# A change to a kernel

A Trainium2 kernel in raw Bass. Each change is traced through the code before it is run; then its result is given, and at the end why.

## The inputs

From the reference program:

~~~python
D_MODEL = 1024
BATCH = 1
SEQ = 128
DEPTH = 2
DEC_BATCH = 1
DEC_SEQ = 512
PAST_LEN = 128
GRID_W = 64
MIX_WIDTH = D_MODEL
CONV_CH = D_MODEL // 4
HYENA_CH = D_MODEL // 4
FOURIER_CH = D_MODEL // 4
HEAD_DIM = 64
N_Q_HEADS = (D_MODEL // 4) // HEAD_DIM
N_KV_HEADS = N_Q_HEADS // 2
Q_PER_KV = N_Q_HEADS // N_KV_HEADS
ATT_CH = N_Q_HEADS * HEAD_DIM
IN_COLS = 2 * CONV_CH + 3 * HYENA_CH + FOURIER_CH + (N_Q_HEADS + 2 * N_KV_HEADS) * HEAD_DIM
CONV_WIDTH = 31
SHORT_WIDTH = 3
HYENA_ORDER = 2
HYENA_EMB = 33
HYENA_FFN = 64
HYENA_DECAY_TARGET = 1e-2
HYENA_FAST_PCT = 0.3
HYENA_SLOW_PCT = 1.5
HYENA_SHIFT = 0.05
WINDOW = 128
ATT_BLOCK = 128
ROPE_BASE = 10000.0
N_GROUPS = 4
EXPERTS_PER_GROUP = 8
N_EXPERTS = N_GROUPS * EXPERTS_PER_GROUP
TOP_K = 2
D_EXPERT = 256
MOE_BLOCK = 256
N_MOD = 6
EPS = 1e-6
NEG_INF = -1e30
kernel_name = "hybrid_prefix_diffusion_trunk_step"
~~~

The reference program's inputs, by name, type and shape:

~~~text
x_prompt: float32 [1, 128, 1024]
x_sample: float32 [1, 512, 1024]
cache_k: float32 [1, 2, 128, 2, 64]
cache_v: float32 [1, 2, 128, 2, 64]
c: float32 [1, 1024]
c_ctx: float32 [1024]
ada_w: float32 [2, 1024, 6144]
ada_b: float32 [2, 6144]
norm1_g: float32 [2, 1024]
norm2_g: float32 [2, 1024]
w_in: float32 [2, 1024, 2048]
conv_dw_w: float32 [2, 31, 256]
conv_dw_b: float32 [2, 256]
conv_ln_g: float32 [2, 256]
conv_ln_b: float32 [2, 256]
hy_short_w: float32 [2, 3, 768]
hy_short_b: float32 [2, 768]
hy_fw1: float32 [2, 33, 64]
hy_fb1: float32 [2, 64]
hy_freq1: float32 [2, 64]
hy_fw2: float32 [2, 64, 64]
hy_fb2: float32 [2, 64]
hy_freq2: float32 [2, 64]
hy_fw3: float32 [2, 64, 1024]
hy_fb3: float32 [2, 1024]
hy_d: float32 [2, 2, 256]
attn_sink: float32 [2, 4]
w_out: float32 [2, 1024, 1024]
router_coarse_w: float32 [2, 1024, 4]
router_coarse_b: float32 [2, 4]
router_fine_w: float32 [2, 1024, 32]
router_fine_b: float32 [2, 32]
exp_gate: float32 [2, 32, 1024, 256]
exp_up: float32 [2, 32, 1024, 256]
exp_down: float32 [2, 32, 256, 1024]
norm_f_g: float32 [1024]
~~~

## The kernel

This version passes the check below. Parts that the changes do not touch are left out, as marked.

~~~python
import numpy as np
import concourse.bass as bass
from concourse import mybir
from contextlib import ExitStack
F32 = mybir.dt.float32
I32 = mybir.dt.int32
U32 = mybir.dt.uint32
ALU = mybir.AluOpType
ACT = mybir.ActivationFunctionType
AX = mybir.AxisListType
P = 128
D = 1024
KC = D // P
LS, LP = 512, 128
T = LS + LP
NT = T // P
DEPTH = 2
CH = 256
TAPS = 31
# ... lines 20 to 24 left out
NG, EPG, NE, FE = 4, 8, 32, 256
TOPK = 2
SLOTS = 2
# ... lines 28 to 33 left out
NOVER = (T * TOPK - 1) // BR
NBLK = -(-(NE + NOVER) // SLOTS) * SLOTS
NSTAT = NE - 2 * SLOTS
UNIT = 2 * D
# ... lines 38 to 43 left out
def constants():
# ... lines 45 to 61 left out
    c["mix_s"] = f(tile_rows(np.concatenate([np.cos(g), np.sin(g)], axis=1) / np.sqrt(LS * CH)))
# ... lines 63 to 67 left out
    lo, hi = np.log(1e-2) / 1.5, np.log(1e-2) / 0.3
# ... lines 69 to 89 left out
def trunk(nc, io, out):
    ctx = ExitStack()
    with ctx:
# ... lines 93 to 96 left out
        def at(base, off, *dims):
            n = int(np.prod(dims))
            v = base[:, off:off + n]
            if len(dims) == 1:
                return v
            names = "abcde"[:len(dims)]
            return v.rearrange("p (" + " ".join(names) + ") -> p " + " ".join(names),
                               **{x: d for x, d in zip(names[1:], dims[1:])})
        X = sb("X", [P, NT, D])
        hT = sb("hT", [P, KC, T])
        yT = sb("yT", [P, KC, T])
        ring = sb("ring", [P, 6, UNIT])
        fwd_s = sb("fwd_s", [P, 4, LS])
        inv_s = sb("inv_s", [P, 4, LS])
        mix_s = sb("mix_s", [P, 4, LS])
# ... lines 112 to 212 left out
        units = [ring[:, i, :] for i in range(6)] + [v.rearrange("p q t -> p (q t)") for v in (inv_s, mix_s, fwd_s)] \
            + [hflat[:, i * UNIT:(i + 1) * UNIT] for i in range(2)]
        gu_units = [[(0, 1), (3, 4), (6, 7)], [(0, 1), (3, 4), (6, 7), (9, 10)]]
# ... lines 216 to 221 left out
        ohs = at(work, 6144, 2 * NT, P)
# ... lines 223 to 241 left out
        before = kept(NT + 1, NE)
# ... lines 243 to 249 left out
        over = rt(NE)
# ... lines 251 to 259 left out
        ohw = rt(2 * NT, NBLK + SLOTS)
# ... lines 261 to 268 left out
        wsl = sb("wsl", [P, 2, NBLK + SLOTS])
# ... lines 270 to 272 left out
        ps = ctx.enter_context(nc.psum_tensor("ps", [P, 8, 512], F32))
# ... lines 274 to 281 left out
        tab_in = sem("tab_in")
# ... lines 283 to 287 left out
        w_full = [sem(f"w_full{b}") for b in range(4)]
        a_full = [sem(f"a_full{b}") for b in range(2)]
        a_used = sem("a_used")
# ... lines 291 to 298 left out
        st_dg = sem("st_dg")
# ... lines 300 to 302 left out
        h_act = sem("h_act")
        h_dve = sem("h_dve")
        cv_mm = sem("cv_mm")
        cv_sig = sem("cv_sig")
        cv_glu = sem("cv_glu")
        cv_tap = sem("cv_tap")
# ... lines 309 to 362 left out
        hy_zn = sem("hy_zn")
# ... lines 364 to 387 left out
        g_mm = sem("g_mm")
# ... lines 389 to 419 left out
        y_fin = sem("y_fin")
        per_layer = {s.num: n for s, n in (
# ... lines 422 to 428 stand in the diff
            (at_t, 20), (at_te, 20), (at_pv, 5), (at_o, 20), (yd_ok, 5),
            (hy_lay, 3), (hy_phase, 2), (hy_sine, 2), (hy_f, 10), (hy_raw, 10), (hy_abs, 10), (hy_eo, 10), (hy_norm, 2),
            (hy_rn, 2), (hy_k, 6), (hy_es, 4), (hy_kd, 4), (hy_ke, 2), (hy_sum, 14), (k_out, 32), (k_in, 32),
            (hy_u, 7), (hy_u1, 7), (hy_uc, 7), (hy_zt, 4), (hy_z, 4), (hy_dz, 4), (hy_fz, 10), (hy_ez, 4),
            (hy_y, 6), (hy_inv, 4), (hy_zn, 4),
# ... lines 434 to 436 left out
            (xg_in[0], 8 * NSTAT), (xg_in[1], 8 * NSTAT), (y_out[0], 8 * NSTAT - 16), (y_out[1], 8 * NSTAT - 16),
            (xt_mm, NSTAT), (xe_ok, NSTAT), (g_mm, NSTAT), (sg_ok, NSTAT), (hm_ok, NSTAT), (ht_mm, NSTAT),
            (he_ok, NSTAT), (y_mm, NSTAT), (ye_ok, NSTAT - 1),
            *((s, 16) for s in yc_in), (ro_wm, 1), (yc_half, 16), (yc_sum, 5), (x_new, 5))}
        def nth(l, s, n):
            return per_layer[s.num] * l + n
# ... lines 443 to 451 stand in the diff
            return n % len(gu_units[l])
        def dn_slot(l, n):
            return n % len(dn_units[l])
        def gu_sem(l, n):
            return w_full[gu_slot(l, n)]
        def dn_sem(l, n):
            return (wd_full + a_full[:1])[dn_slot(l, n)]
        def gu_count(l, n):
            q = gu_slot(l, n)
            return w_count(l, OUT_U + q) + 32 * uses(l, gu_units, q, n + 1)
        def dn_count(l, n):
# ... lines 463 to 477 stand in the diff
                return p - 1
            before_ = [n for n in range(p) if apos[n] == apos[p]]
            return before_[-1] + 1 if before_ else 0
        def norm_event(l, n, t):
            return 10 * l + 5 * n + t
# ... lines 483 to 489 left out
        def filter_parameters(eng, l):
            for dst, src in (
# ... lines 492 to 500 left out
                eng.dma_start(dst, src).then_inc(fpar_in, 16)
        @block.sync
        def _(sp):
            def table(dst, name, done):
                full = dst[:, :] if len(dst.shape) == 2 else dst[:, :, :]
                sp.dma_start(full, io["c_" + name]).then_inc(done, 16)
            def ada_piece(p):
                l, b, k = p // 24, p % 24 // 8, p % 8
                if a_free(p):
                    sp.wait_ge(a_used, a_free(p))
                sp.dma_start(abuf(p, UNIT), io["ada_w"][l].rearrange("(p k) n -> p k n", k=KC)[:, k, UNIT * b:UNIT * (b + 1)]) \
                    .then_inc(a_sem(p), 16)
            def in_unit(l, j):
# ... lines 514 to 530 stand in the diff
                else:
                    sp.wait_ge(hy_u, nth(l, hy_u, 2 * j + 1))
                if j == 3:
                    w = io["w_out"][l][3 * CH:4 * CH, :].rearrange("(g r d) n -> g d r n", g=2, r=2)
                    for g in range(2):
                        sp.dma_start(wbuf(OUT_U + j, 2, D)[g * HD:(g + 1) * HD], w[g]).then_inc(w_full[j % 4], 16)
                    return
                w = io["w_out"][l].rearrange("(i p) n -> p i n", p=P)
                sp.dma_start(wbuf(OUT_U + j, 2, D), w[:, 2 * j:2 * j + 2, :]).then_inc(w_full[j % 4], 16)
# ... lines 540 to 542 left out
            def half_turns(l):
                sp.wait_ge(at_ev, nth(l, at_ev, 6))
                sp.wait_ge(cv_glu, nth(l, cv_glu, 2))
# ... lines 546 to 551 left out
            def gate_rows(l, dst):
                sp.wait_ge(gate_out, nth(l, gate_out, 32))
                src = G_dram[l, 0].rearrange("(a g) h c -> a (g h c)", a=1).to_broadcast([P, 2 * D])
                sp.dma_start(dst.rearrange("p g d -> p (g d)"), src).then_inc(gate_in, 16)
            table(feat, "feat", const_in)
            table(sq, "sq", const_in)
            sp.dma_start(X[:, 0:4, :], io["x_sample"][0].rearrange("(t p) d -> p t d", p=P)).then_inc(x_in, 16)
            sp.dma_start(X[:, 4, :], io["x_prompt"][0]).then_inc(x_in, 16)
            for dst, name in ((win, "win"), (fwd_s, "fwd_s"), (fwd_p, "fwd_p")):
                table(dst, name, win_in)
            for p in range(8):
                ada_piece(p)
            for l in range(DEPTH):
                if l == 0:
                    in_unit(l, 0)
                    in_unit(l, 1)
                    for dst, name in ((mix_p, "mix_p"), (mix_c, "mix_c"), (mix_s, "mix_s")):
# ... lines 569 to 579 stand in the diff
                    for p in range(8, 18):
                        ada_piece(p)
                    sp.wait_ge(hy_kd, 4)
# ... lines 583 to 588 stand in the diff
                in_unit(l, 6)
                if l == 0:
                    ada_piece(23)
                ada_piece(24 + 16 * l)
                half_turns(l)
                in_unit(l, 7)
                out_unit(l, 0)
                sp.wait_ge(fo_a, nth(l, fo_a, 4))
                ada_piece(25 + 16 * l)
# ... lines 598 to 603 left out
                ada_piece(26 + 16 * l)
                ada_piece(27 + 16 * l)
                sp.wait_ge(hy_y, nth(l, hy_y, 3))
                spectra(l, 1)
                for p in range(28, 32):
                    ada_piece(p + 16 * l)
                sp.wait_ge(hy_y, nth(l, hy_y, 6))
                gate_rows(l, g1b)
                def gate_up_in(n, e, done):
                    g, u_ = gu_units[l][gu_slot(l, n)]
                    sp.dma_start(units[g], gate[e]).then_inc(done, 16)
                    sp.dma_start(units[u_], up[e]).then_inc(done, 16)
                def down_in(n, e, done):
                    sp.dma_start(units[dn_units[l][dn_slot(l, n)]], down[e]).then_inc(done, 16)
                def gate_up_next(n):
                    gate_up_in(n, l * NE + n, gu_sem(l, n) if n < NSTAT else d_wg[n % SLOTS])
                def down_next(n):
                    down_in(n, l * NE + n, dn_sem(l, n) if n < NSTAT else d_wd[n % SLOTS])
# ... lines 622 to 624 left out
                ahead_g, ahead_d = len(gu_units[l]), len(dn_units[l])
                sp.wait_ge(hy_inv, nth(l, hy_inv, 4))
                sp.wait_ge(a_used, 32 + 16 * l)
# ... lines 628 to 633 stand in the diff
                gates_out(l, 1)
                gate_up_next(1)
# ... lines 636 to 644 left out
                turns = sp.value_load(nturn[0:1, 0:1], min_val=SLOTS, max_val=(NBLK - NSTAT) // SLOTS)
                for n in range(NSTAT + SLOTS - ahead_d):
                    if n + ahead_d == NSTAT and l > 0:
                        sp.wait_ge(over_clear, l)
                    if n + ahead_g < NSTAT + SLOTS:
                        sp.wait_ge(g_mm, nth(l, g_mm, n + 1))
# ... lines 651 to 656 stand in the diff
                        sp.wait_ge(d_g, j * SLOTS + (s - 1))
                        gate_up_in(NSTAT + s, l * NE + e, d_wg[s])
                        sp.wait_ge(d_y, j * SLOTS + (s - 1))
                        down_in(NSTAT + s, l * NE + e, d_wd[s])
                if l + 1 == DEPTH:
                    sp.dma_start(nfb, io["norm_f_g"].rearrange("(a d) -> a d", a=1).to_broadcast([P, D])).then_inc(tab_in, 16)
# ... lines 663 to 668 left out
                for t in range(NT):
                    if t == 0:
                        sp.dma_start(ycomb[0][:, 0, :], yrow[0][:, 0:D]).then_inc(yc_half, 16)
# ... lines 672 to 684 stand in the diff
                    sp.sem_inc(over_clear)
            for t in range(NT):
                sp.wait_ge(y_fin, t + 1)
                dst = out["y_sample"][0, t * P:(t + 1) * P, :] if t < 4 else out["y_prompt"][0]
                sp.dma_start(dst, X[:, t, :]).then_inc(out_st, 16)
# ... lines 690 to 692 left out
        def _(pool):
            def parameters(l):
                for dst, src in (
                        (prm[0:TAPS, :], io["conv_dw_w"][l]),
# ... lines 697 to 707 left out
                    pool.dma_start(dst, src).then_inc(par_in, 16)
# ... lines 709 to 746 left out
            pool.wait_ge(h_act, NT)
            pool.wait_ge(h_dve, NT)
# ... lines 749 to 753 left out
            for l in range(DEPTH):
# ... lines 755 to 767 left out
                if l + 1 < DEPTH:
                    pool.wait_ge(kv_out, 32 * (l + 1))
                    pool.wait_ge(hy_zn, nth(l, hy_zn, 4))
# ... lines 771 to 804 left out
                with pool.Fori(0, turns) as j:
                    for s in range(SLOTS):
# ... lines 807 to 811 left out
                        pool.tensor_copy(icol[:, s, 1:2], tabs[:, 1, bass.ds(j * SLOTS + (s + NSTAT), 1)]).then_inc(d_ic, 1)
# ... lines 813 to 831 left out
        def _(pe):
            mm = nc.tensor.matmul
            tr = nc.tensor.transpose
            def ada(p):
                l, b, k = p // 24, p % 24 // 8, p % 8
                if k == 0 and p:
                    pe.wait_ge(row_ev, 3 * l + b)
                    pe.wait_ge(mods_ok, nth(l, mods_ok, (0, 3, 5)[b]))
                pe.wait_ge(a_sem(p), a_count(p))
                w = abuf(p, UNIT)
                for g in range(4):
                    last = mm(ps[32 * g:32 * g + 32, 5, :], c_act[:, k, :], w[:, 512 * g:512 * g + 512],
                              start=(k == 0), stop=(k == KC - 1))
                last.then_inc(a_used, 1)
# ... lines 846 to 910 left out
            def columns_of_x(l, n, t, banks):
                e = norm_event(l, n, t)
                pe.wait_ge(xn_ok, e + 1)
                rows = ycomb[t][:, 1, :] if l and n == 0 else xn[t % 2]
                for q in range(2):
                    for i in range(4):
                        k, dst = 4 * q + i, ps[:, banks[q], i * P:(i + 1) * P]
                        last = tr(dst, rows[:, k * P:(k + 1) * P], ident)
                    last.then_inc(n_mm, 1)
# ... lines 920 to 922 left out
            ada(0)
# ... lines 924 to 928 left out
            for t in range(2):
                columns_of_x(0, 0, t, ((0, 1), (2, 3))[t % 2])
            ada(1)
# ... lines 932 to 934 left out
            for t in range(2, NT):
                pe.wait_ge(h_act, t - 1)
                pe.wait_ge(h_dve, t - 1)
                columns_of_x(0, 0, t, ((0, 1), (2, 3))[t % 2])
                filter_rows(0, 0, t)
                ada(t)
            for p in range(5, KC):
                ada(p)
# ... lines 943 to 982 stand in the diff
                w = wbuf(FOUR_U, KC, CH)
                pe.wait_ge(cv_glu, nth(l, cv_glu, 2))
                for t in range(NT):
                    for k in range(KC):
                        last = mm(ps[:, t, 0:CH], hT[:, k, of_tile(t)], w[:, k, :], start=(k == 0), stop=(k == KC - 1))
# ... lines 988 to 990 left out
                    elif l == 0:
                        ada(15 + t)
                pe.wait_ge(tab_in, 112 + 32 * l)
                pe.wait_ge(par_ev, 3 * (l + 1))
                pe.wait_ge(fo_xe, nth(l, fo_xe, 5))
                for c in range(2):
                    for e in range(2):
                        for t in range(2):
                            last = mm(ps[:, (6, 7, 0, 3)[2 * c + e], :], fX[:, 2 * e + t, c:CH:2], mix_s[:, 2 * e + t, :],
                                      start=(t == 0), stop=(t == 1))
                        last.then_inc(fo_a, 1)
                        if l == 0:
                            ada(20 + 2 * c + e)
                for c in range(2):
                    mm(ps[:, 1 + c, 0:CH], fX[:, 4, c:CH:2], mix_p[:, 0, :], start=True, stop=True).then_inc(fo_a, 1)
                pe.wait_ge(w_full[3], w_count(l, ATT_U))
                pe.wait_ge(w_full[0], w_count(l, ATT_U + 1))
                wa = [wbuf(ATT_U + h, 4, 512) for h in range(2)]
# ... lines 1009 to 1036 left out
                pe.wait_ge(cv_tap, nth(l, cv_tap, 2 * TAPS))
# ... lines 1038 to 1042 left out
                for j in range(3):
                    pe.wait_ge(w_full[(HY_U + j) % 4], w_count(l, HY_U + j))
# ... lines 1045 to 1067 left out
                def scores(i, m):
                    if i > 0:
                        pe.wait_ge(at_exp, nth(l, at_exp, 4 * (i - 1) + m + 3))
                    lo, hi = max(i - 1, 0), min(i + 2, 4)
# ... lines 1072 to 1079 left out
                    if i < 4:
                        for g in range(2):
                            p0 = HD * g
                            mm(ps[:, 2 * g + m, P:P + (hi - lo) * P], qrope[p0:p0 + HD, m, i * P:(i + 1) * P],
                               krope[p0:p0 + HD, lo * P:hi * P], start=True, stop=True).then_inc(at_s, 1)
# ... lines 1085 to 1088 left out
                for i in range(NT):
                    lo, hi = max(i - 1, 0), min(i + 2, 4)
# ... lines 1091 to 1118 left out
                for o in range(2):
                    for c in range(2):
                        if o:
                            pe.wait_ge(hy_zn, nth(l, hy_zn, c + 1))
# ... lines 1123 to 1154 left out
                pe.wait_ge(hy_zn, nth(l, hy_zn, 4))
                pe.wait_ge(ya_ok, nth(l, ya_ok, 4))
                for j in range(4):
                    pe.wait_ge(w_full[j], w_count(l, OUT_U + j))
                wo = [wbuf(OUT_U + j, 2, D) for j in range(4)]
                def router(t):
                    e = norm_event(l, 1, t)
                    pe.wait_ge(h_act, e + 1)
                    pe.wait_ge(h_dve, e + 1)
                    if t == EARLY:
                        pe.wait_ge(ro_lg, nth(l, ro_lg, 1))
                    for k in range(KC):
                        last = mm(ps[:, 1, 36 * t:36 * t + 36], hT[:, k, t * P:(t + 1) * P], wr[:, k, :],
                                  start=(k == 0), stop=(k == KC - 1))
                    last.then_inc(ro_mm, 1)
                def rows_of_h(t):
                    for q in range(2):
                        for i in range(4):
                            last = tr(ps[:, 2 + q, i * P:(i + 1) * P], hT[:, 4 * q + i, t * P:(t + 1) * P], ident)
# ... lines 1174 to 1177 left out
                for t in range(NT):
                    for h in range(2):
# ... lines 1180 to 1182 left out
                        for k in range(KC):
                            last = mm(ps[:, (4, 6, 7, 0)[n % 4], :], yT[:, k, t * P:(t + 1) * P],
                                      wo[k // 2][:, k % 2, h * HALF:(h + 1) * HALF], start=(k == 0), stop=(k == KC - 1))
                            if k == KC - 1:
# ... lines 1187 to 1192 stand in the diff
                            elif l == 0:
                                pe.wait_ge(mods_ok, nth(1, mods_ok, 3))
                            columns_of_x(l, 1, t - 1, (2, 3))
# ... lines 1196 to 1198 left out
                columns_of_x(l, 1, NT - 1, (7, 0))
# ... lines 1200 to 1208 left out
                for n in range(2 * NT):
                    pe.wait_ge(ro_1h, nth(l, ro_1h, n + 1))
                    last = mm(ps[:, 7, 0:NBLK + SLOTS], ohs[:, n, :], ohb[:, n, :], start=(n == 0), stop=(n == 2 * NT - 1))
                last.then_inc(ro_tm, 1)
# ... lines 1213 to 1222 stand in the diff
                def rows_in(s):
                    for k in range(4):
                        last = tr(ps[:, 0, k * P:(k + 1) * P], xg[:, s, k * P:(k + 1) * P], ident)
                    return last
                def gate_up(s, n):
                    w = [units[i].rearrange("p (k f) -> p k f", k=KC) for i in gu_units[l][gu_slot(l, n)]]
# ... lines 1229 to 1238 left out
                def down(s, n):
                    wd = units[dn_units[l][dn_slot(l, n)]].rearrange("p (k d) -> p k d", k=2)
# ... lines 1241 to 1248 left out
                for n in range(NSTAT):
# ... lines 1250 to 1252 left out
                    gate_up(s, n).then_inc(g_mm, 1)
# ... lines 1254 to 1287 left out
                with pe.Fori(0, turns) as j:
                    for s in range(SLOTS):
# ... lines 1290 to 1292 left out
                        gate_up(s, NSTAT + s).then_inc(d_g, 1)
# ... lines 1294 to 1304 left out
                        down(s, NSTAT + s).then_inc(d_y, 1)
                pe.wait_ge(d_ye, turns * SLOTS + 1)
                if l + 1 < DEPTH:
# ... lines 1308 to 1321 stand in the diff
            def scaled_rows(l, n, t):
                act.wait_ge(st_dg, norm_event(l, n, t) + 1)
                rows = ycomb[t][:, 1, :] if l and n == 0 else xn[t % 2]
                A(rows, X[:, t, :], ACT.Copy, scale=stat[:, 2, n, t:t + 1]).then_inc(xn_ok, 1)
            def statistics(l, n, t, out_):
                e = norm_event(l, n, t)
# ... lines 1328 to 1330 left out
            def modulate(l, n, t, bank):
                e = norm_event(l, n, t)
                g = 0 if t < 4 else 1
                act.wait_ge(n_mm, 2 * e + 1)
                for i in range(4):
                    last = A(hT[:, i, t * P:(t + 1) * P], ps[:, bank, i * P:(i + 1) * P], ACT.Identity,
                             scale=gain[:, l, n, i, g:g + 1], bias=mods[:, l, 2 * n, i, g:g + 1])
                last.then_inc(h_act, 1)
            def ada_rows(l, b):
                act.wait_ge(a_used, 24 * l + 8 * b + 8)
# ... lines 1341 to 1374 left out
            def raw_rows(t):
                act.wait_ge(n_mm, 2 * t + 1)
                A(hT[:, 0:4, t * P:(t + 1) * P], ps[:, (0, 2)[t % 2], :].rearrange("p (k t) -> p k t", k=4), ACT.Copy).then_inc(h_act, 1)
# ... lines 1378 to 1399 left out
            act.wait_ge(h_act, NT)
            act.wait_ge(h_dve, NT)
            for k in range(KC):
                A(hT[:, k, 0:LS], hT[:, k, 0:LS], ACT.Identity, scale=gain[:, 0, 0, k, 0:1],
# ... lines 1404 to 1407 left out
            for l in range(DEPTH):
                for c in range(2):
# ... lines 1410 to 1412 left out
                    elif l == 0:
# ... lines 1414 to 1417 left out
                    act.wait_ge(cv_mm, nth(l, cv_mm, 2 * c + 1))
                    A(sig[:, c, 0:LS], ps[:, 2 + c, :], ACT.Sigmoid).then_inc(cv_sig, 1)
                if l == 0:
# ... lines 1421 to 1427 stand in the diff
                for t in range(NT):
                    act.wait_ge(fo_x, nth(l, fo_x, t + 1))
# ... lines 1430 to 1526 left out
                for t in range(NT):
                    act.wait_ge(x_mid, nth(l, x_mid, 4 * t + 4))
                    if t >= 2:
                        act.wait_ge(n_mm, 2 * norm_event(l, 1, t - 2) + 2)
# ... lines 1531 to 1543 left out
                if l + 1 < DEPTH:
                    act.wait_ge(hy_zn, nth(l, hy_zn, 4))
# ... lines 1546 to 1554 left out
                for n in range(NSTAT):
                    s = n % SLOTS
                    act.wait_ge(g_mm, nth(l, g_mm, n + 1))
# ... lines 1558 to 1566 left out
                    if l + 1 < DEPTH:
                        if n == 3:
                            filter_sine(l + 1, 0)
                        elif n == 5:
                            filter_sine(l + 1, 1)
                        elif 6 <= n < 6 + NT:
                            filter_abs(l + 1, 0, n - 6)
                        elif n in (12, 13):
                            filter_even(l + 1, 0, n - 12)
                        elif n == 14:
                            filter_store(l + 1, 0)
                        elif 15 <= n < 15 + NT:
                            filter_abs(l + 1, 1, n - 15)
                        elif n in (20, 21):
                            filter_even(l + 1, 1, n - 20)
                        elif n == 22:
# ... lines 1583 to 1587 left out
                        act.wait_ge(d_xt, j * SLOTS + (s + 2))
                        rows_out(1 - s).then_inc(d_xe, 1)
# ... lines 1590 to 1603 stand in the diff
            chain = [0]
            def step(ins):
                chain[0] += 1
                ins.then_inc(dchain, 1)
                dve.wait_ge(dchain, chain[0])
# ... lines 1609 to 1612 left out
            def root(l, n, t):
                e = norm_event(l, n, t)
                dve.wait_ge(st_rt, e + 1)
                return V.reciprocal(stat[:, 2, n, t:t + 1], stat[:, 1, n, t:t + 1])
            def modulate(l, n, t, bank):
                e = norm_event(l, n, t)
                g = 0 if t < 4 else 1
                dve.wait_ge(n_mm, 2 * e + 2)
                for i in range(4):
                    last = V.tensor_scalar(hT[:, 4 + i, t * P:(t + 1) * P], ps[:, bank, i * P:(i + 1) * P],
                                           gain[:, l, n, 4 + i, g:g + 1], mods[:, l, 2 * n, 4 + i, g:g + 1], ALU.mult, ALU.add)
                last.then_inc(h_dve, 1)
# ... lines 1625 to 1630 left out
            def gate_row(l, b):
                r0 = 0 if b == 1 else 64
                dve.wait_ge(a_used, 24 * l + 8 * b + 8)
# ... lines 1634 to 1699 left out
            def raw_rows(t):
                dve.wait_ge(n_mm, 2 * t + 2)
                V.tensor_copy(hT[:, 4:8, t * P:(t + 1) * P], ps[:, (1, 3)[t % 2], :].rearrange("p (k t) -> p k t", k=4)) \
                    .then_inc(h_dve, 1)
            dve.wait_ge(const_in, 32)
            filter_sine(0, 0)
            for t in range(NT):
                root(0, 0, t).then_inc(st_dg, 1)
# ... lines 1708 to 1724 left out
            for l in range(DEPTH):
# ... lines 1726 to 1736 left out
                for c in range(2):
                    dve.wait_ge(cv_sig, nth(l, cv_sig, c + 1))
                    dve.wait_ge(cv_mm, nth(l, cv_mm, 2 * c + 2))
                    V.tensor_tensor(glu[:, c, PAD:PAD + LS], ps[:, c, :], sig[:, c, 0:LS], ALU.mult)
                dve.wait_ge(cv_sig, nth(l, cv_sig, 3))
                for c in range(2):
                    V.tensor_tensor(glu[:, c, 2 * PAD + LS:2 * PAD + T], ps[:, 4, c * P:(c + 1) * P], sig[:, c, LS:T],
                                    ALU.mult).then_inc(cv_glu, 1)
                if l == 0:
                    small_parameters(0)
                dve.wait_ge(cv_glu, nth(l, cv_glu, 2))
                dve.wait_ge(par_ev, 3 * (l + 1))
                for j in range(TAPS):
                    if j == 3 or j == 18 and l == 0:
                        conditioning(l, 1 if j == 3 else 2)
                    for c in range(2):
                        if j == 0:
                            V.tensor_scalar(acc[:, c, :], glu[:, c, j:j + CONV], prmT[:, c, j:j + 1],
                                            prmT[:, c, R_DWB:R_DWB + 1], ALU.mult, ALU.add).then_inc(cv_tap, 1)
                        else:
                            dve.wait_ge(cv_tap, nth(l, cv_tap, 2 * j + c - 1))
                            V.scalar_tensor_tensor(out=acc[:, c, :], in0=glu[:, c, j:j + CONV], scalar=prmT[:, c, j:j + 1],
                                                   in1=acc[:, c, :], op0=ALU.mult, op1=ALU.add).then_inc(cv_tap, 1)
                dve.wait_ge(tab_in, 112)
                dve.wait_ge(at_rot, nth(l, at_rot, 64))
                dve.wait_ge(cv_tap, nth(l, cv_tap, 2 * TAPS))
# ... lines 1763 to 1826 left out
                for o in range(2):
# ... lines 1828 to 1859 left out
                    for c in range(2):
# ... lines 1861 to 1867 left out
                        V.tensor_tensor(u[c], u[c], u[2 + 2 * o + c], ALU.mult).then_inc(hy_zn, 1)
# ... lines 1869 to 1918 left out
                for t in range(NT):
# ... lines 1920 to 1929 left out
                    root(l, 1, t).then_inc(st_dg, 1)
# ... lines 1931 to 1969 left out
                for n in range(2 * NT):
                    V.tensor_scalar(ohb[:, n, :], iota[:, 0:NBLK + SLOTS], bk[:, n:n + 1], iota[:, P + n:P + n + 1],
                                    ALU.is_equal, ALU.mult)
                    V.tensor_scalar(ohs[:, n, :], iota[:, 0:P], sr[:, n:n + 1], None, ALU.is_equal).then_inc(ro_1h, 1)
                dve.wait_ge(ro_1h, nth(l, ro_1h, 2 * NT))
                V.scalar_tensor_tensor(out=ohw[:, :, :], in0=ohb[:, :, :], scalar=0.0,
                                       in1=bc(wgt_[:, :, :].rearrange("p q t -> p (q t)"), NBLK + SLOTS),
                                       op0=ALU.is_gt, op1=ALU.mult).then_inc(ro_w, 1)
                eover = ebt[:, 0:NBLK - NE, :]
                step(V.tensor_tensor(eover, row(cum[:, :], NBLK - NE), bc(iota[:, 0:NBLK - NE], NE), ALU.is_le))
                step(V.tensor_reduce(ebf[:, :], eover, AX.X, ALU.add))
                V.tensor_copy(ebi[:, 0:NE], iota[:, 0:NE])
                V.tensor_scalar(ebi[:, NE:NBLK], ebf[:, :], float(NE - 1), None, ALU.min)
                step(V.tensor_scalar(nturn[:, 1:2], cum[:, NE - 1:NE], float(NE - NSTAT + 1), None, ALU.add))
# ... lines 1984 to 1986 left out
                slots = ps[:, 7, 0:NBLK + SLOTS]
# ... lines 1988 to 1990 left out
                step(V.tensor_scalar(tabi[:, 0, :], tabi[:, 1, :], 1, 1, ALU.arith_shift_right, ALU.logical_shift_left))
                step(V.tensor_scalar(tabi[:, 1, :], tabi[:, 1, :], 1, None, ALU.logical_shift_left))
# ... lines 1993 to 1999 stand in the diff
                    step(V.scalar_tensor_tensor(out=geff[:, s, :], in0=g2h[:, 0, :], scalar=columns[:, 0:1], in1=geff[:, s, :],
                                                op0=ALU.mult, op1=ALU.add))
                turns = dve.value_load(nturn[0:1, 0:1], min_val=SLOTS, max_val=(NBLK - NSTAT) // SLOTS)
                for n in range(NSTAT):
                    s = n % SLOTS
                    slot_gates(s, wsl[:, :, n])
# ... lines 2006 to 2009 left out
                    if n + 1 == NSTAT and l > 0:
# ... lines 2011 to 2014 left out
                    V.tensor_tensor(ye[:, s, :], ps[:, 3, :], geff[:, s, :], ALU.mult) \
                        .then_inc(ye_ok if n + 1 < NSTAT else d_ye, 1)
                    if l + 1 < DEPTH:
                        if n == 2:
                            filter_sine(l + 1, 0)
                        elif n == 4:
                            filter_sine(l + 1, 1)
                        elif 6 <= n < 6 + NT:
# ... lines 2023 to 2037 left out
                with dve.Fori(0, turns) as j:
                    for s in range(SLOTS):
                        i = j * SLOTS + (s + 1)
                        V.tensor_copy(wcol[:, s, :], wsl[:, :, bass.ds(j * SLOTS + (s + NSTAT), 1)]).then_inc(d_gf, 1)
# ... lines 2042 to 2060 left out
                for t in range(NT + 2):
                    if t < NT:
# ... lines 2063 to 2074 stand in the diff
                        V.scalar_tensor_tensor(out=X[:, i, :], in0=X[:, i, :], scalar=stat[:, 2, 0, i:i + 1], in1=nfb,
                                               op0=ALU.mult, op1=ALU.mult).then_inc(y_fin, 1)
                    if l + 1 == DEPTH and 1 <= t <= NT:
                        step(root(DEPTH, 0, t - 1))
                    if t < NT:
                        if t == 0:
# ... lines 2081 to 2086 stand in the diff
          "exp_down norm_f_g").split()
OUTPUTS = {"y_prompt": (1, LP, D), "y_sample": (1, LS, D), "state_k": (1, DEPTH, LP, 2, HD),
# ... lines 2089 to 2104 left out
~~~

## The check

Each version is built for the chip and then run in the instruction-level simulator with its race detector on. The run must end, and the outputs must be finite and agree with the reference within bounds. A version can fail by a data race, a semaphore race, a deadlock, NaN or inf, wrong values, a read of memory that it has not written, or a refusal by the build. The simulator fills memory that was never written with NaN and refuses most reads of bytes that still belong to an earlier tile.

## Change 1, to the kernel above

~~~diff
--- before.py
+++ after.py
@@ -422,7 +422,7 @@
             (a_used, 24), (row_ev, 3), (ada_t, 3), (mods_ok, 8), (par_ev, 3),
             (fpar_in, 128), (par_in, 224),
             (st_sq, 10), (st_rt, 10), (st_dg, 10), (n_mm, 20), (h_act, 10), (h_dve, 10),
-            (cv_mm, 4), (cv_sig, 3), (cv_glu, 2), (cv_tap, 2 * TAPS),
+            (cv_mm, 5), (cv_sig, 3), (cv_glu, 2), (cv_tap, 2 * TAPS),
             (ln_mm, 1), (ln_ctr, 2), (ln_sq, 2), (ln_var, 1), (ln_rt, 2), (ln_out, 2), (ya_ok, 4),
             (fo_x, 5), (fo_xe, 5), (fo_a, 6), (fo_ae, 6), (fo_ac, 4), (fo_be, 2), (fo_b, 2), (yc_ok, 2),
             (at_mm, 5), (at_ev, 8), (at_rot, 64), (at_rope, 3), (kv_out, 32), (at_s, 20), (at_max, 5), (at_exp, 20),
@@ -443,9 +443,10 @@
         CONV_U, FOUR_U, ATT_U, HY_U, OUT_U = 0, 2, 3, 5, 8
         def wbuf(j, *dims):
             return at(ring[:, j % 4, :], 0, *dims)
+        def conv_w(l, h):
+            return at(units[6 + h] if l else ring[:, h, :], 0, 4, 512)
         def w_count(l, j):
-            return 16 * (2 + 3 * l + j // 4) + 16 * ((j % 4 == 3) * l + (j == OUT_U + 3)) + l * 32 * uses(0, gu_units, j % 4, NSTAT) \
-                + 16 * l * apos[32:40].count(j % 4)
+            return 16 * (2 + 3 * l + j // 4) + 16 * ((j % 4 == 3) * l + (j == OUT_U + 3)) + l * 32 * uses(0, gu_units, j % 4, NSTAT)
         def uses(l, slots, q, n):
             return len([i for i in range(n) if i % len(slots[l]) == q])
         def gu_slot(l, n):
@@ -463,15 +464,12 @@
             q = dn_slot(l, n)
             earlier = 16 * l * uses(0, dn_units, q, NSTAT) if q < SLOTS else 16 * apos.count(4)
             return earlier + 16 * uses(l, dn_units, q, n + 1)
-        apos = [(4, 5, 0, 1, 2, 3)[p] if p < 6 else (4, 6)[p % 2] if 24 <= p < 32 or p >= 40 else 2 + p % 2 if p in (34, 35)
-                else 4 + p % 2 for p in range(24 * DEPTH)]
+        apos = [(4, 5, 0, 1, 2, 3)[p] if p < 6 else (4, 6)[p % 2] if 24 <= p < 32 or p >= 40 else 4 + p % 2 for p in range(24 * DEPTH)]
         def abuf(p, *dims):
             return at(ring[:, apos[p], :] if apos[p] < 6 else mix_s.rearrange("p q t -> p (q t)"), 0, *dims)
         def a_sem(p):
             return w_full[apos[p]] if apos[p] < 4 else a_full[min(apos[p], 5) - 4]
         def a_count(p):
-            if p >= 32 and apos[p] < 4:
-                return w_count(1, apos[p]) - 16 - 16 * apos[p:40].count(apos[p]) + 16
             return 16 * (len([n for n in range(p) if min(apos[n], 5) == min(apos[p], 5)]) + 1)
         def a_free(p):
             if p in (25, 41):
@@ -514,17 +512,16 @@
                 lo, n, k0, k1 = {0: (0, 512, 0, 4), 1: (0, 512, 4, 8), 2: (1280, 256, 0, 8), 3: (1536, 512, 0, 4),
                                  4: (1536, 512, 4, 8), 5: (512, 256, 0, 8), 6: (768, 256, 0, 8), 7: (1024, 256, 0, 8)}[j]
                 if j in (4, 5):
-                    sp.wait_ge(cv_mm, nth(l, cv_mm, 4))
+                    if l == 0:
+                        sp.wait_ge(cv_mm, nth(l, cv_mm, 5))
                 elif j == 6:
                     sp.wait_ge(fo_x, nth(l, fo_x, 5))
                 elif j == 7:
                     sp.wait_ge(at_mm, nth(l, at_mm, 5))
                 elif l == 0:
                     sp.wait_ge(a_used, 3 + j)
-                elif j in (2, 3):
-                    sp.wait_ge(a_used, 33 + j)
                 w = io["w_in"][l].rearrange("(k p) n -> p k n", p=P)
-                sp.dma_start(wbuf(j, k1 - k0, n), w[:, k0:k1, lo:lo + n]).then_inc(w_full[j % 4], 16)
+                sp.dma_start(conv_w(l, j) if j < 2 else wbuf(j, k1 - k0, n), w[:, k0:k1, lo:lo + n]).then_inc(w_full[j % 4], 16)
             def out_unit(l, j):
                 if j == 0:
                     sp.wait_ge(at_mm, nth(l, at_mm, 5))
@@ -569,11 +566,6 @@
                         table(dst, name, tab_in)
                 in_unit(l, 2)
                 in_unit(l, 3)
-                if l > 0:
-                    ada_piece(38)
-                    ada_piece(39)
-                    table(mix_s, "mix_s", tab_in)
-                    table(inv_s, "inv_s", tab_in)
                 if l == 0:
                     for dst, name in ((rope, "rope"), (inv_p, "inv_p"), (iota, "iota")):
                         table(dst, name, tab_in)
@@ -583,6 +575,10 @@
                     table(inv_s, "inv_s", tab_in)
                 in_unit(l, 4)
                 in_unit(l, 5)
+                if l > 0:
+                    sp.wait_ge(cv_mm, nth(l, cv_mm, 5))
+                    table(mix_s, "mix_s", tab_in)
+                    table(inv_s, "inv_s", tab_in)
                 if l == 0:
                     for p in range(18, 23):
                         ada_piece(p)
@@ -628,6 +624,10 @@
                 gate_up_next(2)
                 if l:
                     down_next(2)
+                else:
+                    sp.wait_ge(hy_zn, nth(l, hy_zn, 4))
+                    for p in range(32, 40):
+                        ada_piece(p)
                 sp.wait_ge(wo_mm, nth(l, wo_mm, 10))
                 gate_up_next(0)
                 down_next(0)
@@ -651,6 +651,9 @@
                         gate_up_next(n + ahead_g)
                     sp.wait_ge(y_mm, nth(l, y_mm, n + 1))
                     down_next(n + ahead_d)
+                if l + 1 < DEPTH:
+                    in_unit(l + 1, 0)
+                    in_unit(l + 1, 1)
                 with sp.Fori(1, turns) as j:
                     for s in range(SLOTS):
                         e = sp.value_load(ebi[0:1, bass.ds(j * SLOTS + (s + NSTAT), 1)], min_val=0, max_val=NE - 1)
@@ -672,13 +675,6 @@
                         sp.dma_start(ycomb[0][:, 1, :], yrow[0][:, D:2 * D]).then_inc(yc_in[0], 16)
                         continue
                     sp.dma_start(ycomb[t].rearrange("p k d -> p (k d)"), yrow[t]).then_inc(yc_in[t], 16)
-                    if l + 1 < DEPTH and t:
-                        ada_piece(31 + t)
-                if l + 1 < DEPTH:
-                    in_unit(l + 1, 0)
-                    in_unit(l + 1, 1)
-                    ada_piece(36)
-                    ada_piece(37)
                 if l + 1 < DEPTH:
                     sp.wait_ge(over_done, 4 * (l + 1))
                     sp.sem_clear(over_range)
@@ -943,40 +939,56 @@
             filter_spectrum(0, 0, 0)
             ada_columns(0, 0)
             for l in range(DEPTH):
+                wc = [conv_w(l, h) for h in range(2)]
+                def conv_tile(t):
+                    for n, m in enumerate((2, 0, 3, 1)):
+                        for k in range(KC):
+                            dst = ps[:, m, t * P:(t + 1) * P] if t < NT - 1 else ps[:, 4, m * P:(m + 1) * P]
+                            last = mm(dst, wc[k // 4][:, k % 4, m * P:(m + 1) * P], hT[:, k, t * P:(t + 1) * P],
+                                      start=(k == 0), stop=(k == KC - 1))
+                        if t == NT - 2 or t == NT - 1 and n == 3:
+                            last.then_inc(cv_mm, 1)
+                def tile_modulated(t):
+                    pe.wait_ge(h_act, norm_event(l, 0, t + 1))
+                    pe.wait_ge(h_dve, norm_event(l, 0, t + 1))
                 if l:
-                    pe.wait_ge(h_act, norm_event(l, 0, NT))
-                    pe.wait_ge(h_dve, norm_event(l, 0, NT))
+                    columns_of_x(l, 0, 0, (6, 7))
+                    pe.wait_ge(w_full[0], w_count(l, CONV_U))
+                    pe.wait_ge(w_full[1], w_count(l, CONV_U + 1))
+                    for t in range(1, NT):
+                        tile_modulated(t - 1)
+                        columns_of_x(l, 0, t, (6, 7))
+                        conv_tile(t - 1)
+                    tile_modulated(NT - 1)
+                    conv_tile(NT - 1)
                 else:
                     pe.wait_ge(mods_ok, 3)
-                pe.wait_ge(w_full[0], w_count(l, CONV_U))
-                pe.wait_ge(w_full[1], w_count(l, CONV_U + 1))
-                wc = [wbuf(CONV_U + h, 4, 512) for h in range(2)]
-                for c in range(2):
+                    pe.wait_ge(w_full[0], w_count(l, CONV_U))
+                    pe.wait_ge(w_full[1], w_count(l, CONV_U + 1))
+                for c in range(2 if l == 0 else 0):
                     for m in (2 + c, c):
                         for k in range(KC):
-                            if l == 0 and m == 2:
+                            if m == 2:
                                 pe.wait_ge(hm_act, k + 1)
                                 pe.wait_ge(set_up, 3 + k)
                             lhs = wc[k // 4][:, k % 4, m * P:(m + 1) * P]
                             mm(ps[:, m, :], lhs, hT[:, k, 0:LS], start=(k == 0), stop=(k == KC - 1))
                             last = mm(ps[:, 4, m * P:(m + 1) * P], lhs, hT[:, k, LS:T], start=(k == 0), stop=(k == KC - 1))
                             if k == KC - 1:
-                                last.then_inc(cv_mm, 1)
+                                last.then_inc(cv_mm, 1 + (m == 1))
                             place = 4 * (2 * c + (m < 2)) + k // 2
-                            if l == 0 and k % 2 and place == 0:
+                            if k % 2 and place == 0:
                                 filter_spectrum(0, 0, 1)
-                            elif l == 0 and k % 2 and place == 2:
+                            elif k % 2 and place == 2:
                                 filter_rest(0, 0)
-                            elif l == 0 and k % 2 and 0 <= place - 4 < NT:
+                            elif k % 2 and 0 <= place - 4 < NT:
                                 filter_rows(0, 1, place - 4)
-                            elif l == 0 and k % 2 and place in (10, 12):
+                            elif k % 2 and place in (10, 12):
                                 filter_spectrum(0, 1, place // 2 - 5)
-                            elif l == 0 and k % 2 and place == 14:
+                            elif k % 2 and place == 14:
                                 filter_rest(0, 1)
-                            if l == 0 and k % 4 == 3:
+                            if k % 4 == 3:
                                 ada(8 + place // 2)
-                            elif l and k == KC - 1 and place in (3, 7):
-                                ada(38 + place // 4)
                 if l == 0:
                     small_parameters(0)
                 pe.wait_ge(w_full[2], w_count(l, FOUR_U))
@@ -1187,6 +1199,8 @@
                                 last.then_inc(wo_mm, 1)
                         if l and n == 0:
                             ada_columns(1, 2)
+                        if l == 0 and 1 <= n <= 8:
+                            ada(31 + n)
                         if h == 0 and t >= 1:
                             if t >= 2:
                                 pe.wait_ge(hs_ev, nth(l, hs_ev, 2 * (t - 1)))
@@ -1213,10 +1227,10 @@
                 pe.wait_ge(ro_w, l + 1)
                 for q in range(2):
                     for t in range(NT - 1):
-                        mm(ps[:, 5, 0:NBLK + SLOTS], ohs[:, q * NT + t, :], ohw[:, q * NT + t, :],
+                        mm(ps[:, 6, 0:NBLK + SLOTS], ohs[:, q * NT + t, :], ohw[:, q * NT + t, :],
                            start=(q + t == 0), stop=(q * NT + t == 2 * NT - 2))
                 for q in range(2):
-                    last = mm(ps[:, 5, P:P + NBLK + SLOTS], ohs[:, q * NT + NT - 1, :], ohw[:, q * NT + NT - 1, :],
+                    last = mm(ps[:, 6, P:P + NBLK + SLOTS], ohs[:, q * NT + NT - 1, :], ohw[:, q * NT + NT - 1, :],
                               start=(q == 0), stop=(q == 1))
                 last.then_inc(ro_wm, 1)
                 pe.wait_ge(ro_tok, l + 1)
@@ -1308,14 +1322,6 @@
                     pe.sem_inc(over_done)
                     pe.wait_ge(hy_ke, 2 * (l + 2))
                     pe.wait_ge(par_ev, 3 * (l + 2))
-                    for t in range(NT):
-                        e = norm_event(l + 1, 0, t)
-                        if t >= 2:
-                            pe.wait_ge(h_act, e - 1)
-                            pe.wait_ge(h_dve, e - 1)
-                        columns_of_x(l + 1, 0, t, ((0, 1), (2, 3))[t % 2])
-                        for p in ((), (32,), (33, 34), (35,), (36, 37))[t]:
-                            ada(p)
         @block.scalar
         def _(act):
             A = nc.scalar.activation
@@ -1421,7 +1427,7 @@
                     filter_store(0, 1)
                 else:
                     ada_rows(1, 1)
-                act.wait_ge(cv_mm, nth(l, cv_mm, 4))
+                act.wait_ge(cv_mm, nth(l, cv_mm, 5))
                 A(sig[:, :, LS:T], ps[:, 4, 2 * P:4 * P].rearrange("p (c t) -> p c t", c=2), ACT.Sigmoid).then_inc(cv_sig, 1)
                 if l == 0:
                     ada_rows(0, 1)
@@ -1590,14 +1596,14 @@
                 if l + 1 < DEPTH:
                     act.sem_inc(over_done)
                 A(stat[:, 1, 0, 0:1], epsc[:, :], ACT.Sqrt)
-                for t in range(NT + 2):
-                    if l + 1 < DEPTH and 1 <= t <= NT:
-                        scaled_rows(l + 1, 0, t - 1)
-                    if l + 1 < DEPTH and t >= 2:
-                        modulate(l + 1, 0, t - 2, (0, 2)[t % 2])
+                for t in range(NT + 1):
                     if t < NT:
                         act.wait_ge(x_new, nth(l, x_new, t + 1))
                         statistics(l + 1, 0, t, ycomb[t][:, 1, :])
+                    if l + 1 < DEPTH and t:
+                        modulate(l + 1, 0, t - 1, 6)
+                    if l + 1 < DEPTH and t < NT:
+                        scaled_rows(l + 1, 0, t)
         @block.vector
         def _(dve):
             V = nc.vector
@@ -1993,7 +1999,7 @@
                 V.tensor_tensor(tabs[:, :, :], tabi[:, :, :], halfi[:, 0:1].rearrange("p (a b) -> p a b", b=1)
                                 .to_broadcast([P, 2, NBLK + SLOTS]), ALU.bitwise_or).then_inc(ro_tok, 1)
                 dve.wait_ge(ro_wm, l + 1)
-                step(V.tensor_copy(wsl[:, :, :], ps[:, 5, 0:2 * P].rearrange("p (g n) -> p g n", g=2)[:, :, 0:NBLK + SLOTS]))
+                step(V.tensor_copy(wsl[:, :, :], ps[:, 6, 0:2 * P].rearrange("p (g n) -> p g n", g=2)[:, :, 0:NBLK + SLOTS]))
                 dve.wait_ge(gate_in, nth(l, gate_in, 48))
                 def slot_gates(s, columns):
                     step(V.tensor_scalar(geff[:, s, :], g2h[:, 1, :], columns[:, 1:2], None, ALU.mult))
@@ -2063,12 +2069,7 @@
                         first = yc_in[t] if t else yc_half
                         dve.wait_ge(first, nth(l, first, 16))
                         V.tensor_tensor(X[:, t, :], X[:, t, :], ycomb[t][:, 0, :], ALU.add).then_inc(yc_sum, 1)
-                    if l + 1 < DEPTH:
-                        if 1 <= t <= NT:
-                            root(l + 1, 0, t - 1).then_inc(st_dg, 1)
-                        if t >= 2:
-                            modulate(l + 1, 0, t - 2, (1, 3)[t % 2])
-                    elif t >= 2:
+                    if l + 1 == DEPTH and t >= 2:
                         i = t - 2
                         if i == 0:
                             dve.wait_ge(tab_in, 160)
@@ -2081,6 +2082,10 @@
                             dve.wait_ge(yc_in[t], nth(l, yc_in[t], 16))
                         dve.wait_ge(yc_sum, nth(l, yc_sum, t + 1))
                         V.tensor_tensor(X[:, t, :], X[:, t, :], ycomb[t][:, 1, :], ALU.add).then_inc(x_new, 1)
+                    if l + 1 < DEPTH and 1 <= t <= NT:
+                        modulate(l + 1, 0, t - 1, 7)
+                    if l + 1 < DEPTH and t < NT:
+                        root(l + 1, 0, t).then_inc(st_dg, 1)
 INPUTS = ("x_prompt x_sample cache_k cache_v c c_ctx ada_w ada_b norm1_g norm2_g w_in conv_dw_w conv_dw_b "
           "conv_ln_g conv_ln_b hy_short_w hy_short_b hy_fw1 hy_fb1 hy_freq1 hy_fw2 hy_fb2 hy_freq2 hy_fw3 hy_fb3 "
           "hy_d attn_sink w_out router_coarse_w router_coarse_b router_fine_w router_fine_b exp_gate exp_up "
~~~

### Trace

1. The diff, in order.
   - `per_layer`: `cv_mm` goes from 4 to 5 per layer.
   - New `conv_w(l, h)`: `units[6 + h]` for layer 1, ring slot h for layer 0. `w_count` loses its ada term.
   - `apos`: pieces 34 to 39 go to ring 4/5. `a_count` loses its branch for ring slots below 4.
   - `in_unit`: units 4 and 5 wait on `cv_mm` only in layer 0. The waits of units 2 and 3 in layer 1 go. The destination of units 0 and 1 is `conv_w`.
   - SP: the layer 1 reloads of `mix_s` and `inv_s` move behind a `cv_mm` wait. Ada pieces 32 to 39 move into layer 0, after `hy_zn`.
   - SP: `in_unit(l + 1, 0)` and `(l + 1, 1)` move from after the combine loads to before the dynamic `Fori`.
   - PE: layer 1 gets a per-token-tile convolution with transposes in banks 6 and 7. `ada(31 + n)` enters the output projection. The slot-weight matmul moves from bank 5 to bank 6. The tail block of transposes goes.
   - ACT and DVE: `cv_mm` is awaited at 5, the banks become 6 and 7, the tail loops are reordered, and `wsl` is read from bank 6.

2. `cv_mm` counts. In layer 0, m runs 2, 0, 3, 1 with increments 1, 1, 1, 1 + 1, so the total is 5. In layer 1, tile 3 gives four increments in the order 2, 0, 3, 1 and tile 4 gives one at n = 3, again 5. ACT's wait for `2 * c + 1` is met after m = 2 and m = 3 in turn, and DVE's `2 * c + 2` after m = 0 and m = 1. The waits at 5 cover bank 4. The counts agree.

3. Ada pieces 32 to 39. For p = 32, `4 + p % 2` gives ring 4, and p = 33 gives ring 5. SP issues all eight before `sp.wait_ge(wo_mm, nth(l, wo_mm, 10))`. PE runs `ada(31 + n)` for n = 1 to 8, so `ada(39)` comes before the tenth `wo_mm`, at n = 9. The later `gate_up_next(1)` rewrites ring 3 and 4 after that wait. Ring 4 is therefore closed. `a_count(p)` counts pieces whose `min(apos, 5)` is equal, which fits `a_full[0]` and `a_full[1]`. The producers of `mods_ok` 11, which `ada(32)` awaits, stand in left-out lines.

4. `w_count(1, 0)` on `w_full[0]`. The sum is 16 * (2 + 3) = 80 plus 32 * 10 for experts 0, 3, ..., 27 of slot 0. The 80 is one early ada piece, three layer 0 units (0, 4, 8) and this load. Pieces 34 and 35 no longer touch the ring semaphores 2 and 3, which matches the dropped term.

5. What does `conv_w(1, h)` name? `units` is ring 0 to 5, then `inv_s`, `mix_s`, `fwd_s`, then two pieces of `hflat`. So `units[6]` is `inv_s` and `units[7]` is `mix_s`. Each holds 4 * 512 = 2048 floats, one UNIT, so the sizes fit. The reload of the tables waits for `cv_mm` 10 in layer 1, so the convolution has read its weights by then. That side is ordered.

6. Who else owns units 6 and 7 when the new load is issued? `gu_units[0]` is `[(0, 1), (3, 4), (6, 7)]`, and `gu_slot` returns `n % len(gu_units[l])`. NSTAT = 32 - 2 * 2 = 28. The dynamic slots are n = 28, with 28 % 3 = 1 and units 3, 4, and n = 29, with 29 % 3 = 2 and units 6, 7. Dynamic slot s = 1 therefore keeps its gate and up weights in `inv_s` and `mix_s`.

7. The static SP loop by hand, with `ahead_g` = 3. At n = 0 it waits `g_mm` 1 and loads expert 3 into (0, 1). At n = 13 it waits 14 and loads 16 into slot 1. At n = 25 it waits 26 and loads 28 into (3, 4) on `d_wg[0]`. At n = 26 it waits `g_mm` 27 and loads 29 into (6, 7) on `d_wg[1]`. Expert 26 was the previous user of (6, 7), so that load is safe. Nothing in this loop waits for the completion of the load on `d_wg[1]`, nor for the matmuls that read it.

8. The new lines come next: `in_unit(l + 1, 0)` and `in_unit(l + 1, 1)`. Inside, with l = 1 and j = 0 or 1, the tests `j in (4, 5)`, `j == 6`, `j == 7` and `l == 0` are all false, so no wait runs. SP issues `sp.dma_start(conv_w(l, j), ...)` into `inv_s` and `mix_s` straight away, incrementing `w_full[0]` and `w_full[1]`. Could a `y_mm` wait of the loop cover this? The loop stops at NSTAT + SLOTS - `ahead_d`, and its waits are for static experts, at most 28. PE's `gate_up(1, 29)` runs in `with pe.Fori(0, turns)`, after every static matmul. No `y_mm` or `g_mm` value shows that it has run.

9. Consequences on the first trip. The DMA of expert 29 (gate to unit 6, up to unit 7) and the DMA of `w_in` write the same bytes with no wait between them. The Trainium skill's DMA page says that two DMAs through the same engine and queue are not ordered, and that only a completion semaphore gives an order. PE's trip 0, s = 1 reads units 6 and 7 in `gate_up(s, NSTAT + s)` against the same unordered `w_in` write.

10. Later trips. `turns` has min_val SLOTS = 2, so `sp.Fori(1, turns)` runs at least once. Its `gate_up_in(NSTAT + s, ...)` for s = 1 writes units 6 and 7 again, behind `d_g`. SP has never awaited the `w_in` loads, so this is one more write against write. It also leaves expert weights where layer 1's convolution expects `w_in`. Wrong values would follow from that too, but later, in layer 1.

11. Remaining places. In the tail, PE's transposes for layer 1 use banks 6 and 7 alternately with `tile_modulated(t - 1)` ahead of each, so ACT and DVE have emptied the banks. `conv_tile` writes banks 0 to 4, disjoint from 6 and 7. `start` clears bits over a whole bank, but each tile's group is finished before the next opens. The ACT tail at t issues `statistics` for t, `modulate` for t - 1 and `scaled_rows` for t; DVE issues `x_new`, `modulate` for t - 1 and `root` for t. At t = 0 no modulate exists, and PE's first transpose needs only `xn_ok`, so no cycle appears. Bank 6 for `ro_wm` is read by DVE after its `ro_wm` wait.

12. The fault of steps 8 and 9 is in the layer 0 expert phase, is present on every schedule, and needs no unseen line. It should surface before layer 1's wrong values. The forecast is a race report on `inv_s` or `mix_s`, between the layer 1 `w_in` loads and expert slot 29's gate and up weights.

Verdict before the run: it fails with a data race (chance of passing: 4 in 100).

### Result

The version failed with a data race.

~~~text
RaceCondition: Single-core race (core 0)
WRITE(inv_s) without proper synchronization with prior op WRITE(inv_s) that updates d_wg1 to 16, but this WRITE only waited on d_wg1 >= 0. Both are SDMA packets (numbered per (queue, engine) ring, over the whole run, in the order their producers registered them): prior is packets on HWDGE queue of SP (qSPDynamicHW) engines 0,1,2,3,4,5,6,7,8,9,10,11,12,13,14,15 (#166 on engine 0); current is packets on HWDGE queue of SP (qSPDynamicHW) engines 0,1,2,3,4,5,6,7,8,9,10,11,12,13,14,15 (#170 on engine 0): same ring (engine 0), but no packet from #166 up to (not including) #170 carries DMB or WB, and  [cut]
Prior Instruction I-344 :  SP DMACopy wait:S[g_mm]>=27 out=[dt.float32@inv_s_set:[[2048, 128], [1, 2048]]] in=[dt.float32@in_exp_gate_set+7602176:[[2048, 128], [1, 2048]]] queue=qSPDynamicHW mode=Copy oob_is_err=True cce_op=AluOpType.bypass single_packet=False ant_dge_precooked=True  update:S[d_wg1]+=16
Current Instruction I-350 :  SP DMACopy out=[dt.float32@inv_s_set:[[2048, 128], [512, 4], [1, 512]]] in=[dt.float32@in_w_in_set+2097152:[[2048, 128], [262144, 4], [1, 512]]] queue=qSPDynamicHW mode=Copy oob_is_err=True cce_op=AluOpType.bypass single_packet=False ant_dge_precooked=True  update:S[w_full0]+=16
~~~

## Trying a fix

Steps 6 to 9 found it: I-344 is expert 29's gate load into `inv_s` (`g_mm` >= 27, `d_wg1` to 16), I-350 the unawaited `w_in` load. It belongs after the `Fori`, behind the final `d_g`. Units 4 and 5 also share `w_full` unordered with units 0 and 1; a landing wait cures that.

~~~diff
--- before.py
+++ after.py
@@ -515,4 +515,6 @@
                     if l == 0:
                         sp.wait_ge(cv_mm, nth(l, cv_mm, 5))
+                    else:
+                        sp.wait_ge(w_full[j % 4], w_count(l, j - 4))
                 elif j == 6:
                     sp.wait_ge(fo_x, nth(l, fo_x, 5))
@@ -652,7 +654,4 @@
                     sp.wait_ge(y_mm, nth(l, y_mm, n + 1))
                     down_next(n + ahead_d)
-                if l + 1 < DEPTH:
-                    in_unit(l + 1, 0)
-                    in_unit(l + 1, 1)
                 with sp.Fori(1, turns) as j:
                     for s in range(SLOTS):
@@ -662,4 +661,8 @@
                         sp.wait_ge(d_y, j * SLOTS + (s - 1))
                         down_in(NSTAT + s, l * NE + e, d_wd[s])
+                if l + 1 < DEPTH:
+                    sp.wait_ge(d_g, turns * SLOTS)
+                    in_unit(l + 1, 0)
+                    in_unit(l + 1, 1)
                 if l + 1 == DEPTH:
                     sp.dma_start(nfb, io["norm_f_g"].rearrange("(a d) -> a d", a=1).to_broadcast([P, D])).then_inc(tab_in, 16)
~~~

PE raises `d_g` `turns * SLOTS` times, the last after reading units 6 and 7, so the `w_in` loads follow every expert load and read there. PE needs nothing later from SP for that count, so no cycle appears. In layer 1, units 4 and 5 follow the counted increments on `w_full[0]` and `w_full[1]`. The main risk is a second fault in left-out lines: another user of bank 5, which now holds ada rows through the expert phase. Chance of passing: 62 in 100.

The patched version passed the check.

The run confirms that the check finds nothing more; the patched version was not run on a chip. The patch cures the fault, giving up the prefetch's overlap with the dynamic loop. The forecast's "every expert load and read there" holds for layer 0 only: layer 1's experts also use units 6 and 7, later. No run tested the added `w_full` wait alone. By the printed lines, without it, unit 4's increment of `w_full[0]` is ordered neither after PE's wait for unit 0 nor after unit 0's own increment, and the same holds for units 5 and 1. A left-out wait could still order them.

## Why change 1 failed

A unit is free for a new load once a wait covers its last load and its last read, directly or through a later event. Dynamic slot 1 loads units 6 and 7 anew on each trip, so the final `d_g` is such a wait; no `g_mm` or `y_mm` value stands for it. Before the change, units 0 and 1 went to ring 0 and 1, which no dynamic slot's gate or up weights use in layer 0, and were issued after the combine loads.

A chip could compute wrong values too (not run): the Trainium skill's DMA page says one queue does not order two writes, and even in issue order PE could read `w_in` values as expert weights.

The trace in hindsight. The forecast before the first run was right. Steps 5 to 8 decided it: the unit numbers, 29 % 3 = 2, and the absence of any wait in `in_unit` for units 0 and 1 of layer 1.

Step 1 is false in "pieces 34 to 39 go to ring 4/5". Only 34 and 35 change; the old `apos` already gave 36 to 39 `4 + p % 2`. The same step is false in "Ada pieces 32 to 39 move into layer 0": SP already issued 32 to 37 at the end of its layer 0 pass, and only 38 and 39 come from layer 1's. Nothing later used either sentence.

Step 3 left the producers of `mods_ok` 11 open. The patched version keeps those ada lines and passed, so the checker found no fault there. Step 4 checked the count on `w_full[0]` but not the order of its increments: with the `cv_mm` wait gone in layer 1, no printed wait orders unit 4's load after unit 0's. The run stopped before that point.

Step 11 is inexact in two places. Each tile's transposes use both bank 6 and bank 7, not one of them in turn, and `tile_modulated(t - 1)` stands ahead of tiles 1 to 4 only, so nothing printed there shows that the banks are free for tile 0. The later write of step 10 was not reached; the patched version still makes it, but ahead of the `w_in` loads.

To carry over. When a weight prefetch moves ahead of a dynamic expert loop, compute which units the dynamic slots hold by the modulo rule. Then find the wait in the issuing queue that covers the last load and the last matmul on each unit the prefetch overwrites.
